# A change to a kernel

A Trainium2 kernel in raw Bass. Each change is traced through the code before it is run; then its result is given, and at the end why.

## The inputs

From the reference program:

~~~python
D_MODEL = 1024
BATCH = 1
SEQ = 512
DEPTH = 1
DEC_BATCH = 8
DEC_SEQ = 4
PAST_LEN = 4096
PAGE_SIZE = 128
N_BRANCH = 4
BRANCH_W = D_MODEL // N_BRANCH
GDN_H = 4
GDN_DK = 64
GDN_DV = BRANCH_W // GDN_H
HG_H = 4
HG_DK = 64
HG_DV = BRANCH_W // HG_H
SSD_H = 8
SSD_P = BRANCH_W // SSD_H
SSD_N = 64
SSD_G = 2
ML_H = 4
ML_DK = 64
ML_DV = BRANCH_W // ML_H
CONV_K = 4
CHUNK = 64
D_FF = -(-8 * D_MODEL // (3 * 256)) * 256
EPS = 1e-6
NEG = -1e30
GDN_CONV_W = 2 * GDN_H * GDN_DK + GDN_H * GDN_DV
SSD_CONV_W = SSD_H * SSD_P + 2 * SSD_G * SSD_N
IN_SPLITS = (GDN_CONV_W, GDN_H * GDN_DV, GDN_H, GDN_H,
             HG_H * HG_DK, HG_H * HG_DK, HG_H * HG_DV, HG_H * HG_DV,
             SSD_H * SSD_P, SSD_CONV_W, SSD_H,
             ML_H * ML_DK, ML_H * ML_DK, ML_H * ML_DV, ML_H * ML_DV, ML_H, ML_H,
             N_BRANCH * D_MODEL)
kernel_name = 'hybrid_gdn_hgrn2_ssd_mlstm_step'
~~~

## The kernel

This version passes the check below. Parts that the changes do not touch are left out, as marked.

~~~python
from contextlib import ExitStack
import numpy as np
import concourse.bass as bass
from concourse import mybir
F32 = mybir.dt.float32
F32R = mybir.dt.float32r
U32 = mybir.dt.uint32
ALU = mybir.AluOpType
ACT = mybir.ActivationFunctionType
AX = mybir.AxisListType
P = 128
# ... lines 12 to 18 stand in the diff
HN = TA // 2
NT = T // P
FF = 2816
KF = FF // P
# ... lines 23 to 25 left out
R = 4
SLOT = 2048
MIX_ORDER = [0, 1, 2, 9, 10, 4, 5, 6, 11, 12, 13]
EARLY = 2 * len(MIX_ORDER)
MIX_ORDER += [8, 14]
Z_ORDER = [3, 7]
GROUP_COLS = [0, 256, 512, 768, 1032, 1288, 1544, 1800, 2056, 2312, 2568, 2832, 3088, 3344, 3600]
C_GB, C_GA, C_DT, C_MI, C_MF, C_GATE = 1024, 1028, 2824, 3856, 3860, 3864
# ... lines 34 to 41 left out
ADA_ORDER = [0, 1, 4, 5, 2, 3, 6, 7]
# ... lines 43 to 45 left out
LAG = 8
PIECE = KF // 2 * P
# ... lines 48 to 54 stand in the diff
V_SN, V_GN, V_HN, V_MN, V_2 = 122, 124, 125, 126, 127
def host_constants():
# ... lines 57 to 76 left out
class Chain:
    def __init__(self, sem, stages):
        self.sem, self.stages = sem, stages
        self.at = {(t, name): n for n, (t, name, _) in enumerate(stages)}
    def begin(self, eng, t, name):
        n = self.at[(t, name)]
        if n:
            eng.wait_ge(self.sem, n)
    def after(self, eng, t, name):
        eng.wait_ge(self.sem, self.at[(t, name)] + 1)
# ... lines 87 to 168 left out
ADA_READ = {v: RESULT[(u, 1)] + 1 for u, (kind, v) in enumerate(SEQUENCE) if kind == "ada"}
# ... lines 170 to 210 left out
def shared_order(chains):
    free = {"pe": 0.0, "dve": 0.0, "act": 0.0}
    at = {c: 0 for c in chains}
    when = {}
    ready = {c: 0.0 for c in chains}
    out, unit, part_, evac = [], 0, 0, []
# ... lines 217 to 221 left out
    while unit < UNITS or any(at[c] < len(chains[c]) for c in chains):
# ... lines 223 to 238 left out
        late, freed = when.get(("s", NT, "s_statec")), when.get(("x", ADA_READ[6]))
        late = max(late, freed + LOADED) if late is not None and freed is not None else None
        if split < (EARLY if late is None else len(mix_tiles)):
            e, side = stage_ // 2, stage_ % 2
# ... lines 243 to 280 left out
        elif c == "x":
# ... lines 282 to 288 left out
            if part_ == PARTS[kind]:
                unit, part_ = unit + 1, 0
# ... lines 291 to 300 left out
def trunk(nc, A, O):
    ctx = ExitStack()
    with ctx:
        ctx.enter_context(nc.allow_non_contiguous_dma(reason="state vectors, a few KB"))
        def sb(name, shape):
            return ctx.enter_context(nc.sbuf_tensor(name, shape, F32))
        def sem(name):
            return ctx.enter_context(nc.semaphore(name))
        ps = ctx.enter_context(nc.psum_tensor("ps", [P, 8, 512], F32))
        cst = sb("cst", [P, K_N])
        vt = sb("vt", [P, V_2])
        mod = sb("mod", [P, 6 * KD, NB + 1])
        coef = sb("coef", [P, KD, NB + 1])
        rstd = sb("rstd", [P, TA])
        colp = sb("colp", [P, 4])
        hcol = sb("hcol", [P, 2, 6])
# ... lines 317 to 328 stand in the diff
        S_cn = sb("S_cn", [P, 2, 2, DK])
        S_c, S_n = S_cn[:, 0], S_cn[:, 1]
        Q_n = sb("Q_n", [P, 2, NB])
        eG = sb("eG", [P, 2, NB])
        eH = sb("eH", [P, 2, NB])
        eR = sb("eR", [P, 4, NB])
        twice = [("ring", [P, R, SLOT]),
# ... lines 336 to 347 stand in the diff
        ada_rows = part(4744, 2048)
        cT = part(C0 - 256, KD * 32).rearrange("p (k b) -> p k b", b=32)
        xT0 = part(0, KD * TA).rearrange("p (k n) -> p k n", n=TA)
        xT = xT0
# ... lines 352 to 375 left out
        h_lo = hT_parts[:, :, :]
        w_hi, w_lo = ([scr_parts[:, B0 + (2 * e + q) * PIECE:B0 + (2 * e + q + 1) * PIECE] for e in range(2)] for q in range(2))
        def mix_weights(i, e):
            n, c = load_of[("mixer", i // 2)], i % 2
            return (b[:, n % R, :].rearrange("p (k c) -> p k c", k=KD)[:, 4 * e:4 * e + 4, c * P:(c + 1) * P] for b in (ring, ring_parts))
        last_tile = 2 * len(MIX_ORDER) - 1
        def mix_hi(i, e):
            b = wx_hi[:, e, :] if i % 2 == 0 or i == last_tile else pj_parts[:, MO + e, 0:512]
# ... lines 384 to 390 stand in the diff
        rms = [[Er[:, :], Vr[:, :]]] + [[pj[:, f, :], pj[:, f + 1, :]] for f in (0, 2, 8)]
        gates = [pj[:, f, :] for f in GBUF] + [Er[:, :], Vr[:, :]]
        def piece(m):
# ... lines 394 to 399 left out
            if m < M_FFA:
                n, e = first["wout"] + (m - M_WOUT) // 2, m % 2
                return n, ring[:, n % R, :].rearrange("p (k c) -> p k c", k=KD)[:, :, e * P:(e + 1) * P]
            if m < M_FFB:
                n, e = first["ffa"] + (m - M_FFA) // 2, m % 2
                return n, ring[:, n % R, :].rearrange("p (k e c) -> p k e c", k=KD, e=2)[:, :, e, :]
# ... lines 406 to 413 stand in the diff
        ones = cst[:, K_ONE:K_ONE + P]
        def neg(t):
# ... lines 416 to 418 left out
        d_cst, d_vec, d_x, d_c, d_wsm, d_row, d_hist, d_st = (sem(n) for n in
            ("d_cst", "d_vec", "d_x", "d_c", "d_wsm", "d_row", "d_hist", "d_st"))
        d_q = {n: sem(f"d_q_{n}") for n in ("gdn", "hgrn", "ssd", "mlstm")}
        d_wb = [sem("d_wb0"), sem("d_wb1")]
        d_xout, d_xin = sem("d_xout"), sem("d_xin")
        d_tail_g, d_tail_s = sem("d_tail_g"), sem("d_tail_s")
        w_split_hi, w_split = sem("w_split_hi"), sem("w_split")
        w_done = sem("w_done")
        gate_read = sem("gate_read")
        act_hi, act_split = sem("act_hi"), sem("act_split")
        normed = sem("normed")
        high_done = sem("high_done")
        z_ready, rows_out = sem("z_ready"), sem("rows_out")
        q_out = {n: sem(f"q_out_{n}") for n in ("ssd", "gdn", "hgrn", "mlstm")}
        x_split_hi, x_split, x_half = sem("x_split_hi"), sem("x_split"), sem("x_half")
        h_split_hi, h_split = sem("h_split_hi"), sem("h_split")
        rms_ready, branch_ready = sem("rms_ready"), sem("branch_ready")
        merged = sem("merged")
        squared = sem("squared")
        y_ready, y_done, y_act, y_dve = (sem(n) for n in ("y_ready", "y_done", "y_act", "y_dve"))
        w_in_slot = [sem(f"w_in_slot{n}") for n in range(R)]
        w_used = sem("w_used")
        d_ada = [sem(f"d_ada{n}") for n in range(4)]
        x_turned, x_copied, x_squared, x_summed, turned = (sem(n) for n in ("x_turned", "x_copied", "x_squared", "x_summed", "turned"))
        zeroed, c_clear = sem("zeroed"), sem("c_clear")
# ... lines 444 to 449 stand in the diff
        pre = Chain(pre_s, [(0, n, e) for n, e in pre])
# ... lines 451 to 454 left out
        order = shared_order({"g": gdn.stages, "h": hgrn.stages, "s": rest.stages})
# ... lines 456 to 462 stand in the diff
        first, n = {}, 0
        for kind, count in phases:
            first[kind] = n
            n += count
        counts = dict(phases)
        window, last_unit, load_of = [("ada1", n) for n in range(4)], {}, {}
        for u, (kind, v) in enumerate(SEQUENCE):
# ... lines 470 to 474 left out
            if kind == "ada":
                for e in range(2):
# ... lines 477 to 489 stand in the diff
            sp.dma_start(xstok(pj), A["x_sample"].rearrange("b t d -> (b t) d")).then_inc(d_x, 16)
# ... lines 491 to 495 left out
            def load(kind, slot, idx):
                full = ring[:, slot, :]
                if kind in ("ada1", "ada2", "mixer", "z", "wout"):
                    src = kp({"ada1": "ada_w", "ada2": "ada_w", "mixer": "w_in", "z": "w_in", "wout": "w_out"}[kind])
                    if kind in ("mixer", "z"):
                        c0 = GROUP_COLS[(MIX_ORDER if kind == "mixer" else Z_ORDER)[idx]]
                    else:
                        c0 = {"ada1": ADA_ORDER[idx % 8] * 256, "ada2": 2048 + idx * 256}.get(kind, idx * 256)
                    dst = full.rearrange("p (k c) -> p k c", k=KD)
                    for h in range(2):
                        sp.dma_start(dst[:, 4 * h:4 * h + 4, :], src[:, 4 * h:4 * h + 4, bass.ds(c0, 256)]).then_inc(w_in_slot[slot], 16)
                elif kind == "gate":
                    dst = full.rearrange("p (k e c) -> p k e c", k=KD, e=2)
                    for e in range(2):
                        c0 = C_GATE + (2 * (idx % 2) + e) * D + idx // 2 * P
                        sp.dma_start(dst[:, :, e, :], kp("w_in")[:, :, c0:c0 + P]).then_inc(w_in_slot[slot], 16)
                elif kind == "ffa":
                    dst = full.rearrange("p (k e c) -> p k e c", k=KD, e=2)
                    for e in range(2):
                        sp.dma_start(dst[:, :, e, :], kp("ffn_w_in")[:, :, bass.ds(idx * P + e * FF, P)]).then_inc(w_in_slot[slot], 16)
                else:
                    dst = full[:, 0:11 * P].rearrange("p (k c) -> p k c", c=P)
                    e, d = idx
                    for k0, k1 in ((0, 6), (6, 11)):
                        sp.dma_start(dst[:, k0:k1, :], kp("ffn_w_out")[:, 11 * e + k0:11 * e + k1, bass.ds(d * P, P)]).then_inc(w_in_slot[slot], 16)
# ... lines 521 to 534 left out
            def slot_of(kind, idx):
                return (first[kind] + idx) % R
# ... lines 537 to 553 left out
            for at, c0, w in ((R_G, C_GA, 4), (R_S, C_DT, 8), (R_M, C_MF, 4), (R_B, C_GB, 4), (R_I, C_MI, 4)):
                sp.dma_start(wsm[:, :, at:at + w], kp("w_in")[:, :, c0:c0 + w]).then_inc(d_wsm, 16)
            for at, name, c in ((R_G, "gdn_dt_bias", 0), (R_S, "ssd_dt_bias", 0), (R_M, "ml_b_f", 0),
                                (R_G, "gdn_a_log", 1), (R_S, "ssd_a_log", 1), (R_M, "ml_b_i", 2)):
# ... lines 558 to 563 stand in the diff
                stored_at[0] += 16
            def heads(dst, S):
# ... lines 566 to 646 left out
            for idx in range(R):
                sp.wait_ge(w_split, M_GATE + 2 * (counts["gate"] - R + idx) + 2)
                load("wout", slot_of("wout", idx), idx)
                if idx % 2 == 0:
                    lift_weights(6 + idx // 2)
# ... lines 652 to 671 stand in the diff
                yt = ytok(pj, t)
                store(O[0][0, t * P:(t + 1) * P, :] if t < NT else O[1].rearrange("b t d -> (b t) d"), yt)
            sp.wait_ge(stored, stored_at[0])
# ... lines 675 to 679 left out
        def _(pool):
# ... lines 681 to 696 left out
        def _(pe):
# ... lines 698 to 756 left out
            def three(out, wh, wl, hi, lo, start, stop):
                mm(out, wh, hi, start, False)
                mm(out, wl, hi, False, False)
                return mm(out, wh, lo, False, stop)
# ... lines 761 to 1162 left out
            def rest_pe():
# ... lines 1164 to 1171 left out
                for n in range(3):
                    rest.begin(pe, PRE, f"s_rcol{n}")
                    for t in range(2 * n, min(2 * n + 2, NT + 1)):
                        c0, w = t * P, (P if t < NT else NS)
# ... lines 1176 to 1322 left out
            def product(m, bank, hi, lo, start=True, stop=True, at=None, tiles_split=None, tiles=act_split):
                pe.wait_ge(w_split, (m if at is None else at) + 1)
                wh, wl = parts(m)
                n = len(hi)
                for k in range(n):
                    if tiles_split is not None:
                        pe.wait_ge(tiles, tiles_split + k + 1)
                    for h in range(2):
                        c = slice(h * HN, (h + 1) * HN)
                        o = ps[:, bank + h, 0:HN]
                        mm(o, wh[:, k, :], hi[k][:, c], start and k == 0, False)
                        mm(o, wl[:, k, :], hi[k][:, c], False, False)
                        last = mm(o, wh[:, k, :], lo[k][:, c], False, stop and k == n - 1)
                last.then_inc(w_done, 1)
            h_parts = [h_hi[:, k, :] for k in range(KD)], [h_lo[:, k, :] for k in range(KD)]
            for k in range(M_WOUT + LAG):
# ... lines 1339 to 1349 left out
                if k >= M_GATE + LAG:
# ... lines 1351 to 1356 left out
                    if j >= 2:
                        pe.wait_ge(lin_read, j - 1)
# ... lines 1359 to 1363 left out
            pe.drain().then_inc(mid_s, 1)
            mid.begin(pe, 0, "ss2")
            for j in range(KD):
                if j >= 2:
                    pe.wait_ge(tile_read, tiles_before["wout"] + j - 1)
                product(M_WOUT + j, 2 * (j % 2), m_hi, m_lo, tiles_split=0 if j == 0 else None)
# ... lines 1370 to 1385 stand in the diff
                for e in range(2):
                    wh, wl = parts(M_FFA + e)
                    for h in range(2):
                        c = slice(h * HN, (h + 1) * HN)
                        last = three(ps[:, 4 * e + h, 0:HN], wh[:, k, :], wl[:, k, :], h_hi[:, k, c], h_lo[:, k, c], k == 0, k == KD - 1)
# ... lines 1391 to 1400 stand in the diff
                for e in range(2):
                    c = slice(11 * e, 11 * e + 11)
# ... lines 1403 to 1409 stand in the diff
            sum_squares(0, 1)
            def turn(t, bank, k0=0):
# ... lines 1412 to 1419 left out
            pe.drain().then_inc(mid_s, 1)
            pe.wait_ge(tile_read, tiles_before["ffb"] + KD)
# ... lines 1422 to 1433 left out
        def _(act):
# ... lines 1435 to 1456 left out
            two = lambda b: b.rearrange("p (h n) -> p h n", h=2)
            def weights_high(i, e):
                raw, _ = mix_weights(i, e)
# ... lines 1460 to 1482 left out
            def read_group(g):
# ... lines 1484 to 1493 left out
                else:
                    c0 = 16 + 4 * v
# ... lines 1496 to 1566 left out
            def rest_act():
# ... lines 1568 to 1589 left out
                for n, f in enumerate(CONV_S):
                    rest.begin(act, PRE, f"s_silu{n}")
                    act.activation(pj[:, f, :], s_acc[:, 544 * (n % 2):544 * (n % 2 + 1)], ACT.Silu).then_inc(rest_s, 1)
# ... lines 1593 to 1600 left out
            for chain, t, name, engine in order:
# ... lines 1602 to 1605 left out
                elif engine == "act":
                    next(gens[chain])
# ... lines 1608 to 1615 stand in the diff
            high(0)
            hgrn.after(act, PAIRS[-1], "h_outc1")
            high(1)
            def z_out(m):
                act.wait_ge(w_done, m + 1)
                act.wait_ge(q_out[("gdn", "hgrn")[m // 2]], 64)
                act.activation(two(pj[:, Z_TILES[m], :]), ps[:, 2 * (m % 2):2 * (m % 2) + 2, 0:HN], ACT.Copy).then_inc(gate_read, 1)
            def gate_out(k):
                act.wait_ge(w_done, M_GATE + k + 1)
                if k >= len(gates):
                    act.wait_ge(lin_read, k - len(gates) + 1)
                act.activation(two(gates[k % len(gates)]), ps[:, 2 * (k % 2):2 * (k % 2) + 2, 0:HN], ACT.Sigmoid).then_inc(gate_read, 1)
            def merged_high(d):
                act.wait_ge(merged, d + 1)
                act.activation(m_hi[d], merged_t(pj, d), ACT.Copy).then_inc(act_hi, 1)
# ... lines 1631 to 1654 left out
            for z in (GZ, GZ + 1, HG, HG + 1):
                act.activation(pj[:, z, :], pj[:, z, :], ACT.Silu).then_inc(z_ready, 1)
# ... lines 1657 to 1667 left out
            act.wait_ge(lin_done, 4 * KD - 3)
            merged_high(6)
# ... lines 1670 to 1706 stand in the diff
                w = P if t < NT else NS
                act.wait_ge(y_done, t + 1)
                act.activation(ytok(pj, t)[:, 0:512], ps[0:w, Y_BANK[t], :], ACT.Identity, scale=coef[0:w, 0, t:t + 1]).then_inc(y_act, 1)
        @block.vector
        def _(dve):
            MUL, ADD, SUB = ALU.mult, ALU.add, ALU.subtract
# ... lines 1713 to 1728 left out
            def done(chain):
                dve.drain().then_inc(chain.sem, 1)
# ... lines 1731 to 1740 left out
            for d in range(KD):
                dve.wait_ge(x_copied, d + 1)
                dve.tensor_tensor(hT[:, d, :], xT0[:, d, :], xT0[:, d, :], MUL).then_inc(x_squared, 1)
            def ada_bias(c0, c1):
                return vt[:, V_ADAB + c0:V_ADAB + c1].unsqueeze(2).to_broadcast([P, c1 - c0, 9])
            def first_modulation(k0):
                for c in (k0, KD + k0):
                    tt(mod[:, c:c + 4, :], ps[:, 2 + k0 // 4, c * 9:(c + 4) * 9].rearrange("p (c b) -> p c b", b=9), ada_bias(c, c + 4), ADD)
                coefficients(V_N1, 0, k0, k0 + 4)
# ... lines 1750 to 1763 stand in the diff
                dve.wait_ge(x_split_hi, 2 * i + e + 1)
                dve.tensor_tensor(lo, raw, mix_hi(i, e).bitcast(F32), SUB).then_inc(x_split, 1)
# ... lines 1766 to 1769 left out
            for k0 in (0, 4):
# ... lines 1771 to 1776 left out
                dve.wait_ge(h_split_hi, tile_count(k0) - 1)
                dve.tensor_tensor(h_lo[:, k0:k0 + 4, T:TA], hT[:, k0:k0 + 4, T:TA], h_hi[:, k0:k0 + 4, T:TA].bitcast(F32), SUB).then_inc(h_split, 1)
# ... lines 1779 to 1803 left out
            two = lambda b: b.rearrange("p (h n) -> p h n", h=2)
# ... lines 1805 to 2049 left out
            def gdn_dve():
                yield from gdn_pre()
                for t in PAIRS:
# ... lines 2053 to 2076 left out
                    for q in range(2):
                        own = cols[:, t:t + 2, 0, T_G + q:T_G + 4:2].unsqueeze(3).to_broadcast([P, 2, 2, DK])
                        side = lambda x: x[:, q * 256:(q + 1) * 256].rearrange("m (j p l) -> m j p l", j=2, p=2)
# ... lines 2080 to 2128 left out
            def hgrn_dve():
                yield from hgrn_pre()
                for t in PAIRS:
# ... lines 2132 to 2139 left out
                    def level_diff(n):
                        s = LEVELS[n]
                        x, e = (b.rearrange("k p (b i) -> k p b i", i=2 * s) for b in (g, E_))
                        mid = x[:, :, :, s - 1:s].to_broadcast([P, 2, w // (2 * s), s])
# ... lines 2144 to 2361 left out
            def low(m, at=None):
                _, src = piece(m)
                hi, lo = parts(m)
                dve.wait_ge(w_split_hi, (m if at is None else at) + 1)
                dve.tensor_tensor(lo, src, hi.bitcast(F32), SUB).then_inc(w_split, 1)
# ... lines 2367 to 2426 left out
            def residual(pieces, d, c0):
                par = d % 2
# ... lines 2429 to 2436 left out
                dve.drain().then_inc(tile_read, 1)
# ... lines 2438 to 2449 left out
                        dve.drain()
            for d in range(KD):
# ... lines 2452 to 2492 stand in the diff
                    low(M_FFB + 2 * d + 2)
                    low(M_FFB + 2 * d + 3)
                residual(M_FFB + 2 * d + 2, d, 40)
                square(d)
                dve.drain()
                dve.tensor_scalar(xT[:, d, :], xT[:, d, :], vt[:, V_NF + d:V_NF + d + 1], None, MUL).then_inc(y_ready, 1)
# ... lines 2499 to 2503 left out
            for t in range(NT + 1):
                w = P if t < NT else NS
                dve.wait_ge(y_done, t + 1)
                dve.tensor_scalar(ytok(pj, t)[:, 512:1024], ps[0:w, Y_BANK[t] + 1, :], coef[0:w, 0, t:t + 1], None, MUL).then_inc(y_dve, 1)
# ... lines 2508 to 2511 left out
    at = NT * D + 2 * D + (idx - R) * SLOT
# ... lines 2513 to 2555 left out
~~~

## The check

Each version is built for the chip and then run in the instruction-level simulator with its race detector on. The run must end, and the outputs must be finite and agree with the reference within bounds. A version can fail by a data race, a semaphore race, a deadlock, NaN or inf, wrong values, a read of memory that it has not written, or a refusal by the build. The simulator fills memory that was never written with NaN and refuses most reads of bytes that still belong to an earlier tile.

## Change 1, to the kernel above

~~~diff
--- before.py
+++ after.py
@@ -12,7 +12,8 @@
 D = 1024
 KD = D // P
 T = 512
-B0, C0, SCR = 5120, 8704, 11264
+B0, C0, SCR = 5120, 8704, 11520
+W0, WD = 4352, 1024
 NB, ND = 8, 4
 NS = NB * ND
 TA = T + NS
@@ -48,7 +49,10 @@
 M_GATE = len(Z_TILES)
 M_WOUT = M_GATE + 4 * KD
 M_FFA = M_WOUT + KD
-M_FFB = M_FFA + 2 * KF
+CL = 3
+SU = KF - CL
+M_FFB = M_FFA + 2 * CL
+LAST_UNIT = 7 * (SU - 1)
 K_ID, K_B64, K_ONE, K_NEGS, K_RST, K_OWN, K_SGN, K_SUM = 0, 128, 256, 384, 416, 960, 968, 969
 K_M64, K_NEG64, K_ID64, K_N = 978, 1362, 1426, 1490
 V_ADAB, V_N1, V_N2, V_NF, V_GCW, V_GCB, V_SCW, V_SCB, V_1 = 0, 48, 56, 64, 72, 96, 102, 118, 122
@@ -317,12 +321,9 @@
         dcol = sb("dcol", [P, 2])
         hrow = sb("hrow", [P, 264])
         cols = sb("cols", [P, NT + 1, 4, NCOL])
-        Rr = sb("Rr", [P, TA])
         Er = sb("Er", [P, TA])
         Vr = sb("Vr", [P, TA])
         pair_buf = (Er, Vr)
-        MTr = sb("MTr", [P, TA])
-        kg = sb("kg", [P, 2, TA])
         S_g = sb("S_g", [P, 2, DK])
         S_h = sb("S_h", [P, 2, DK])
         S_s = sb("S_s", [P, 4, 32])
@@ -336,12 +337,15 @@
                  ("hT", [P, KD, TA]),
                  ("pj", [P, 30, TA]),
                  ("scr", [P, SCR]),
-                 ("high", [P, KD, TA])]
+                 ("high", [P, KD, TA]),
+                 ("kg", [P, 2, TA]),
+                 ("MTr", [P, TA]),
+                 ("Rr", [P, TA])]
         guards = [nc.sbuf_tensor(name, shape, F32) for name, shape in twice]
-        ring, hT, pj, scr, _ = (g.__enter__() for g in guards)
+        ring, hT, pj, scr, _, kg, MTr, Rr = (g.__enter__() for g in guards)
         for g in reversed(guards):
             g.__exit__(None, None, None)
-        ring_parts, hT_parts, pj_parts, scr_parts, h_hi = (ctx.enter_context(nc.sbuf_tensor(name + "_parts", shape, F32R)) for name, shape in twice)
+        ring_parts, hT_parts, pj_parts, scr_parts, h_hi, kg_parts, MTr_parts, Rr_parts = (ctx.enter_context(nc.sbuf_tensor(name + "_parts", shape, F32R)) for name, shape in twice)
         x_out = nc.dram_tensor("x_scratch", [P, KD * TA], F32, kind="Internal").ap()
         def part(at, n):
             return scr[:, at:at + n]
@@ -384,7 +388,8 @@
             return b.rearrange("p (k c) -> p k c", c=P)
         m_hi = [pj_parts[:, f, :] for f in MERGED_HI]
         m_lo = [pj_parts[:, f, :] for f in MERGED]
-        f_hi = [pj_parts[:, i, :] for i in range(8)] + [h_hi[:, i, :] for i in range(8)] + [h_lo[:, i, :] for i in range(KF - 16)]
+        f_hi = ([pj_parts[:, i, :] for i in range(4)] + [h_hi[:, i, :] for i in range(4)] + [h_lo[:, i, :] for i in range(4)]
+                + [pj_parts[:, i, :] for i in range(4, 8)] + [h_hi[:, i, :] for i in range(4, 8)] + [h_lo[:, i, :] for i in range(4, 6)])
         f_lo = [pj_parts[:, 8 + i, :] for i in range(KF)]
         wb_slot = [kg[:, :, :].rearrange("p a n -> p (a n)")[:, 0:KD * P].rearrange("p (n c) -> p n c", c=P),
                    pj[:, 22:24, :].rearrange("p a n -> p (a n)")[:, 0:KD * P].rearrange("p (n c) -> p n c", c=P)]
@@ -406,8 +411,41 @@
             n = first["ffb"] + m - M_FFB
             return n, ring[:, n % R, 0:PIECE].rearrange("p (k c) -> p k c", c=P)
         def parts(m):
-            n = KD if m < M_FFB else KF // 2
-            return (b[m % 2][:, 0:n * P].rearrange("p (k c) -> p k c", c=P) for b in (w_hi, w_lo))
+            if m < M_WOUT:
+                return (b[m % 2][:, 0:KD * P].rearrange("p (k c) -> p k c", c=P) for b in (w_hi, w_lo))
+            if m < M_FFB:
+                at = W0 + WD * ((0, 3)[m % 2] if m < M_FFA else (0, 5, 3)[(m - M_FFA) % 3])
+                where = ((at, KD * P), (at + WD, KD * P))
+            else:
+                where = (((W0 + 4 * WD, PIECE), (W0 + 4 * WD + PIECE, PIECE)), ((W0, PIECE), (W0 + PIECE, PIECE)))[m % 2]
+            return (scr_parts[:, at:at + n].rearrange("p (k c) -> p k c", c=P) for at, n in where)
+        def double(s, j, f32=False):
+            at = W0 + WD * ((5 * s + j) % 7)
+            return (scr if f32 else scr_parts)[:, at:at + WD].rearrange("p (k c) -> p k c", c=P)
+        A_HIGH, S_LOW, S_HIGH, S4_BOTH, B_HIGH = range(5)
+        lower, upper = slice(0, 4), slice(4, 8)
+        def raw_unit(s, parts=False):
+            n = first["ffa"] + CL + s
+            return n, (ring_parts if parts else ring)[:, n % R, :].rearrange("p (k e c) -> p k e c", k=KD, e=2)
+        hn = pj[:, 22:30, :]
+        halves = (slice(0, HN), slice(HN, TA))
+        quarter = lambda t: t.rearrange("p a n -> p (a n)").rearrange("p (k n) -> p k n", n=HN)
+        T2_raw, T1_raw = quarter(pj[:, 2:4, :]), quarter(pj[:, 6:8, :])
+        T4_raw = [b[:, :].rearrange("p (k n) -> p k n", n=HN) for b in (MTr, Rr)]
+        T3_raw = hn[:, lower, halves[1]]
+        T2_hi, T2_lo, T1_hi, T1_lo = (quarter(pj_parts[:, at:at + 2, :]) for at in (0, 2, 4, 6))
+        T4_hi = quarter(kg_parts[:, :, :])
+        T4_lo = [b[:, :].rearrange("p (k n) -> p k n", n=HN) for b in (MTr_parts, Rr_parts)]
+        T3_hi, T3_lo = h_hi[:, lower, halves[1]], h_lo[:, lower, halves[1]]
+        first_copy, side = rstd[:, halves[0]], rstd[:, halves[1]]
+        def sw_banks(s):
+            return (2, 3, 6, 7) if s % 2 == 0 else (0, 1, 4, 5)
+        def sw_gate(s):
+            return pair_buf[(s + 1) % 2]
+        def s4_raw(s):
+            if s == 0:
+                return pj[:, 26, 0:512].rearrange("p (k c) -> p k c", c=P)
+            return double(s, S4_BOTH, True)[:, upper, :]
         ident = cst[:, K_ID:K_ID + P]
         sum_groups = cst[:, K_SUM:K_SUM + NB + 1]
         b64 = cst[:, K_B64:K_B64 + P]
@@ -444,6 +482,9 @@
         x_done, x_read = sem("x_done"), sem("x_read")
         tile_read = sem("tile_read")
         lin_done, lin_read = sem("lin_done"), sem("lin_read")
+        raw_ready, t_ready, t_high, t_split = (sem(n) for n in ("raw_ready", "t_ready", "t_high", "t_split"))
+        op_sum, op_high, op_split, op_done = (sem(n) for n in ("op_sum", "op_high", "op_split", "op_done"))
+        first_copied, side_read, silu_done, f_done = (sem(n) for n in ("first_copied", "side_read", "silu_done", "f_done"))
         stored = sem("stored")
         pre_s, gdn_s, hgrn_s, rest_s, mid_s = sem("pre"), sem("gdn"), sem("hgrn"), sem("rest"), sem("mid")
         pre = [("silc", "act"), ("ct", "pe"), ("ctc", "dve"), ("xc", "act"), ("rs1", "act"), ("norm1", "act")]
@@ -456,7 +497,7 @@
         mid = [("mod2", "dve")]
         for n in range(4):
             mid += [(f"o_sq{n}", "dve"), (f"o_ss{n}", "pe"), (f"o_rs{n}", "act")]
-        mid += [("up", "pe"), ("upc", "dve"), ("ss2", "pe"), ("rs2", "act"), ("ffa", "pe"), ("ffac", "dve"), ("ss3", "pe"),
+        mid += [("up", "pe"), ("upc", "dve"), ("ss2", "pe"), ("rs2", "act"), ("ss3", "pe"),
                 ("rs3", "act"), ("cols3", "pe"), ("colc3", "dve")]
         mid = Chain(mid_s, [(0, n, e) for n, e in mid])
         phases = [("ada1", 4), ("window", len(MIX_ORDER) + 16), ("z", len(Z_ORDER)), ("gate", 16), ("wout", 4), ("ffa", 22), ("ffb", 16)]
@@ -477,13 +518,14 @@
                     load_of[("ada2", 2 * v + e)] = len(window)
                     window.append(("ada2", 2 * v + e))
                     last_unit[("ada2", 2 * v + e)] = RESULT[(u, 1)]
-        tiles_before = {"wout": 0, "ffa": 8, "ffb": 30}
+        tiles_before = {"wout": 0, "ffa": KD, "ffb": KD + CL}
         def landed(eng, slot, n):
             if isinstance(n, int):
                 eng.wait_ge(w_in_slot[slot], 32 * (n // R + 1))
             else:
                 eng.wait_ge(w_in_slot[slot], n * (32 // R) + (32 - slot * (32 // R)))
         block = ctx.enter_context(nc.Block())
+        stored_early = 0
         @block.sync
         def _(sp):
             sp.dma_start(xtok(pj), A["x_prompt"][0].rearrange("(a p) d -> p a d", p=P)).then_inc(d_x, 16)
@@ -558,6 +600,7 @@
                 w = A[name].shape[1]
                 sp.dma_start(colp[at:at + w, c:c + 1], A[name].rearrange("o h -> h o")).then_inc(d_row, 16)
             sp.dma_start(hrow[64:68, 0:NB * 5:5], A["state_mlstm_m"][0].rearrange("b h -> h b")).then_inc(d_st, 16)
+            nonlocal stored_early
             stored_at = [0]
             def store(dst, src):
                 sp.dma_start(dst, src).then_inc(stored, 16)
@@ -652,20 +695,20 @@
             for idx in range(R):
                 sp.wait_ge(w_split, M_WOUT + 2 * idx + 2)
                 load("ffa", slot_of("ffa", idx), idx)
-            with sp.Fori(0, 4) as i:
-                for r in range(R):
-                    sp.wait_ge(w_split, i * (2 * R) + (M_FFA + 2 * r + 2))
-                    load("ffa", slot_of("ffa", r), i * R + (R + r))
-            for idx in range(5 * R, counts["ffa"]):
-                sp.wait_ge(w_split, M_FFA + 2 * (idx - R) + 2)
+            for idx in range(R, counts["ffa"]):
+                if idx - R < CL:
+                    sp.wait_ge(w_split, M_FFA + 2 * (idx - R) + 2)
+                else:
+                    sp.wait_ge(op_done, 7 * (idx - R - CL) + 6)
                 load("ffa", slot_of("ffa", idx), idx)
             for idx in range(R):
-                sp.wait_ge(w_split, M_FFB - 2 * (R - idx) + 2)
+                sp.wait_ge(op_done, 7 * (SU - R + idx) + 6)
                 load("ffb", slot_of("ffb", idx), (idx % 2, idx // 2))
             with sp.Fori(0, 3) as i:
                 for r in range(R):
                     sp.wait_ge(w_split, i * R + (M_FFB + r + 1))
                     load("ffb", slot_of("ffb", r), (r % 2, i * 2 + (2 + r // 2)))
+            stored_early = stored_at[0]
             for t in range(NT + 1):
                 sp.wait_ge(y_act, t + 1)
                 sp.wait_ge(y_dve, t + 1)
@@ -1370,16 +1413,15 @@
             for n in range(2):
                 sum_squares(n, 0)
             pe.drain().then_inc(mid_s, 1)
-            mid.begin(pe, 0, "ffa")
             pe.wait_ge(act_split, KD + 1)
             def ffa(idx, par):
                 later = not isinstance(idx, int) or idx >= 2
                 if later:
                     pe.wait_ge(tile_read, idx + (tiles_before["ffa"] - 1))
-                product(M_FFA, 2 * par, *h_parts, at=idx * 2 + M_FFA)
+                product(M_FFA + 2 * idx, 2 * par, *h_parts)
                 if later:
                     pe.wait_ge(lin_read, idx + (4 * KD - 1))
-                product(M_FFA + 1, 4 + 2 * par, *h_parts, at=idx * 2 + (M_FFA + 1))
+                product(M_FFA + 2 * idx + 1, 4 + 2 * par, *h_parts)
             pe.wait_ge(w_split, M_FFA + 2)
             for k in range(KD):
                 pe.wait_ge(act_split, KD + 2 + k)
@@ -1391,10 +1433,44 @@
                     if k == KD - 1:
                         last.then_inc(w_done, 1)
             ffa(1, 1)
-            with pe.Fori(0, KF // 2 - 1) as i:
-                for r in range(2):
-                    ffa(i * 2 + (2 + r), r)
-            pe.drain().then_inc(mid_s, 1)
+            ffa(2, 0)
+            def seventh(bank, w, w_low, b, b_low, start):
+                o = ps[:, bank, 0:HN]
+                for k in range(4):
+                    last = three(o, w[:, k, :], w_low[:, k, :], b(k), b_low(k), start and k == 0, k == 3)
+                last.then_inc(op_done, 1)
+            def unit(s):
+                b0, b1, b2, b3 = sw_banks(s)
+                _, low_ = raw_unit(s, True)
+                a_hi, s_lo, s_hi, s4, b_hi = (double(s, j) for j in range(5))
+                at = lambda t: lambda k: t[:, k, :]
+                of_h = lambda k0, c: ((lambda k: h_hi[:, k0 + k, c]), (lambda k: h_lo[:, k0 + k, c]))
+                pe.wait_ge(op_split, 5 * s + 1)
+                if s < 2:
+                    pe.wait_ge(tile_read, tiles_before["ffa"] + s + 2)
+                    pe.wait_ge(lin_read, 4 * KD + s + 2)
+                else:
+                    pe.wait_ge(silu_done, 2 * (s - 2) + 1)
+                seventh(b0, a_hi[:, lower, :], low_[:, lower, 0, :], *of_h(0, halves[0]), True)
+                pe.wait_ge(op_split, 5 * s + (4 if s else 2))
+                pe.wait_ge(t_split, 1)
+                if s >= 2:
+                    pe.wait_ge(side_read, 4 * (s - 1))
+                seventh(b1, s_hi[:, upper, :], s_lo[:, upper, :], at(T2_hi), at(T2_lo), True)
+                if s == 0:
+                    pe.wait_ge(op_split, 3)
+                    pe.wait_ge(t_split, 5)
+                seventh(b3, b_hi[:, lower, :], low_[:, lower, 1, :], at(T3_hi), at(T3_lo), True)
+                seventh(b2, s_hi[:, lower, :], s_lo[:, lower, :], at(T1_hi), at(T1_lo), True)
+                pe.wait_ge(op_split, 5 * s + 5)
+                pe.wait_ge(first_copied, s + 1)
+                seventh(b0, a_hi[:, upper, :], low_[:, upper, 0, :], *of_h(4, halves[0]), False)
+                pe.wait_ge(side_read, 4 * s + 1)
+                seventh(b3, b_hi[:, upper, :], low_[:, upper, 1, :], at(T4_hi), lambda k: T4_lo[k // 2][:, k % 2, :], False)
+                pe.wait_ge(side_read, 4 * s + 2)
+                seventh(b2, s4[:, lower, :], s4[:, upper, :], *of_h(4, halves[1]), False)
+            for s in range(SU):
+                unit(s)
             def ffb(d, par, kind):
                 if kind == "later":
                     pe.wait_ge(tile_read, d + (tiles_before["ffb"] - 1))
@@ -1403,7 +1479,7 @@
                     product(M_FFB + e, 2 * par, f_hi[c], f_lo[c], e == 0, e == 1, at=d * 2 + (M_FFB + e),
                             tiles_split=2 * KD + 1 + 11 * e if kind == "first" else None)
             for d in range(2):
-                pe.wait_ge(tile_read, tiles_before["ffb"] + (d - 1))
+                pe.wait_ge(f_done, SU - 1 + d)
                 ffb(d, d, "first" if d == 0 else "second")
             for d in range(2, KD):
                 ffb(d, d % 2, "later")
@@ -1608,8 +1684,12 @@
             def high(m, at=None, n_at=None):
                 n, src = piece(m)
                 landed(act, n % R, n if n_at is None else n_at)
-                if m >= 2:
-                    act.wait_ge(w_done, (m if at is None else at) + (-1))
+                if m < M_FFA and m >= 2:
+                    act.wait_ge(w_done, m - 1)
+                elif M_FFA <= m < M_FFB:
+                    act.wait_ge(w_done, (M_FFA - 1, M_FFA - 8, M_FFA, M_FFA + 1, M_FFA + 2, M_FFA + 3)[m - M_FFA])
+                elif at is not None:
+                    act.wait_ge(w_done, at + (-1))
                 hi, _ = parts(m)
                 act.activation(hi, src, ACT.Copy).then_inc(w_split_hi, 1)
             rest.after(act, NT, "m_normc")
@@ -1670,37 +1750,116 @@
             merged_high(7)
             for j in range(KD):
                 high(M_WOUT + j + 2)
+            high(M_FFA + 2)
             rsqrt(mid, "rs2", two(rstd[:, :]), ps[:, 4:6, 0:HN], 1.0 / D)
             act.wait_ge(normed, KD + 3)
-            act.activation(h_hi[:, :, T:TA], hT[:, :, T:TA], ACT.Copy).then_inc(high_done, 1)
+            act.activation(h_hi[:, :, T:TA], hn[:, :, T:TA], ACT.Copy).then_inc(high_done, 1)
             for k in range(KD):
                 act.wait_ge(normed, KD + k + 4)
-                act.activation(h_hi[:, k, 0:T], hT[:, k, 0:T], ACT.Identity, bias=mod[:, 24 + k, 0:1]).then_inc(high_done, 1)
-            def ff_act(i, r, last=False):
-                e = r % 2
-                m = M_FFA + 2 * ((r + 1) % R) if not last else M_FFB
-                for q in range(2):
-                    at = i * 2 + (M_FFA + 2 + q)
-                    high(m + q, at=at, n_at=i + (first["ffa"] + 1) if not last else None)
-                    if q == 0:
-                        act.wait_ge(w_done, i * 2 + (M_FFA + 1))
-                        act.wait_ge(lin_read, i + (4 * KD - 1))
-                        act.activation(two(pair_buf[e][:, :]), ps[:, 2 * e:2 * e + 2, 0:HN], ACT.Silu).then_inc(tile_read, 1)
-            with act.Fori(0, KF // R) as i:
-                for r in range(R):
-                    ff_act(i * R + r, r)
-            ff_act(KF - 2, 0)
-            for k in range(8):
+                act.activation(h_hi[:, k, 0:T], hn[:, k, 0:T], ACT.Identity, bias=mod[:, 24 + k, 0:1]).then_inc(high_done, 1)
+            for k in range(KD):
+                act.wait_ge(act_split, KD + 2 + k)
+                act.activation(hn[:, k, 0:T], hn[:, k, 0:T], ACT.Identity, bias=mod[:, 24 + k, 0:1]).then_inc(raw_ready, 1)
+            def silu(i):
+                e = i % 2
+                act.wait_ge(w_done, i * 2 + (M_FFA + 1))
+                act.wait_ge(lin_read, i + (4 * KD - 1))
+                act.activation(two(pair_buf[e][:, :]), ps[:, 2 * e:2 * e + 2, 0:HN], ACT.Silu).then_inc(tile_read, 1)
+            def freed(s, j):
+                if s > 1 or s == 1 and j >= 2:
+                    back, op = ((2, 7), (2, 6), (1, 5), (1, 4), (1, 4))[j]
+                    act.wait_ge(op_done, 7 * (s - back) + op)
+                elif s == 1:
+                    act.wait_ge(w_done, M_FFA + 5)
+                else:
+                    act.wait_ge(w_done, (M_FFA + 4, M_FFA + 4, M_FFA, M_FFA + 6, M_FFA + 6)[j])
+            def high_a(s):
+                n, raw = raw_unit(s)
+                landed(act, n % R, n)
+                freed(s, A_HIGH)
+                act.activation(double(s, A_HIGH), raw[:, :, 0, :], ACT.Copy).then_inc(op_high, 1)
+            def high_b(s):
+                _, raw = raw_unit(s)
+                act.wait_ge(op_sum, 3 * s + 2)
+                freed(s, B_HIGH)
+                act.activation(double(s, B_HIGH), raw[:, :, 1, :], ACT.Copy).then_inc(op_high, 1)
+            def high_s4(s):
+                act.wait_ge(op_sum, 3 * s + 3)
+                freed(s, S4_BOTH)
+                act.activation(double(s, S4_BOTH)[:, lower, :], s4_raw(s), ACT.Copy).then_inc(op_high, 1)
+            def high_s(s):
+                act.wait_ge(op_sum, 3 * s + 1)
+                freed(s, S_HIGH)
+                act.activation(double(s, S_HIGH), double(s, S_LOW, True), ACT.Copy).then_inc(op_high, 1)
+            def copy_first(s):
+                act.wait_ge(op_done, 7 * s + 1)
+                if s:
+                    act.wait_ge(side_read, 4 * (s - 1) + 1)
+                act.activation(first_copy, ps[:, sw_banks(s)[0], 0:HN], ACT.Copy).then_inc(first_copied, 1)
+            def silu_a(s):
+                act.wait_ge(op_done, 7 * s + 5)
+                if s >= 2:
+                    act.wait_ge(f_done, s - 1)
+                else:
+                    act.wait_ge(lin_read, 4 * KD + s + 2)
+                act.activation(sw_gate(s)[:, halves[0]], ps[:, sw_banks(s)[0], 0:HN], ACT.Silu).then_inc(silu_done, 1)
+            def silu_b(s):
+                act.wait_ge(side_read, 4 * s + 4)
+                act.activation(sw_gate(s)[:, halves[1]], sw_gate(s)[:, halves[1]], ACT.Silu).then_inc(silu_done, 1)
+            silu(0)
+            high(M_FFA + 3)
+            high(M_FFA + 4)
+            act.wait_ge(t_ready, 1)
+            act.activation(T2_hi, T2_raw, ACT.Copy).then_inc(t_high, 1)
+            act.activation(T1_hi, T1_raw, ACT.Copy).then_inc(t_high, 1)
+            silu(1)
+            high(M_FFA + 5)
+            for n in range(2):
+                act.activation(T4_hi[:, 2 * n:2 * n + 2, :], T4_raw[n], ACT.Copy).then_inc(t_high, 1)
+            high_a(0)
+            high_s(0)
+            silu(2)
+            high_b(0)
+            act.wait_ge(t_ready, 2)
+            act.activation(T3_hi, T3_raw, ACT.Copy).then_inc(t_high, 1)
+            high_s4(0)
+            for s in range(SU):
+                if s:
+                    silu_b(s - 1)
+                if s + 1 < SU:
+                    high_a(s + 1)
+                copy_first(s)
+                if s + 1 < SU:
+                    high_b(s + 1)
+                    high_s4(s + 1)
+                    silu_a(s)
+                    high_s(s + 1)
+            def f_high(k):
                 act.activation(f_hi[k], pj[:, 8 + k, :], ACT.Copy).then_inc(act_hi, 1)
-            ff_act(KF - 1, 1, last=True)
-            mid.after(act, 0, "ffac")
-            for k in range(8, KF):
-                act.activation(f_hi[k], pj[:, 8 + k, :], ACT.Copy).then_inc(act_hi, 1)
+            act.wait_ge(op_done, LAST_UNIT)
+            high(M_FFB)
+            act.wait_ge(f_done, SU - 1)
+            act.wait_ge(op_done, LAST_UNIT + 2)
+            for k in range(4):
+                f_high(k)
+            act.wait_ge(op_done, LAST_UNIT + 3)
+            for k in range(4, 6):
+                f_high(k)
+            silu_a(SU - 1)
+            for k in range(6, 11):
+                f_high(k)
+            silu_b(SU - 1)
+            act.wait_ge(op_done, LAST_UNIT + 7)
+            high(M_FFB + 1)
+            for k in range(11, KF):
+                if k == KF - 1:
+                    act.wait_ge(f_done, SU)
+                f_high(k)
             with act.Fori(0, 3) as i:
                 for r in range(R):
                     high(M_FFB + (2 + r) % R, at=i * R + (M_FFB + 2 + r), n_at=i * R + (first["ffb"] + 2 + r))
             for q in range(2):
-                high(M_FFB + 14 + q)
+                high(M_FFB + 14 + q, at=M_FFB + 14 + q, n_at=first["ffb"] + 14 + q)
             rsqrt(mid, "rs3", two(rstd[:, :]), ps[:, 4:6, 0:HN], 1.0 / D)
             mid.after(act, 0, "colc3")
             for t in range(NT + 1):
@@ -1750,14 +1909,14 @@
             def coefficients(w0, c0, a=0, b=KD):
                 ts(coef[:, a:b, :], mod[:, c0 + KD + a:c0 + KD + b, :], 1.0, None, ADD)
                 tt(coef[:, a:b, :], coef[:, a:b, :], vt[:, w0 + a:w0 + b].unsqueeze(2).to_broadcast([P, b - a, 9]), MUL)
-            def normalise_samples(x, c0, a=0, b=KD):
-                hs = hT[:, a:b, T:TA]
+            def normalise_samples(x, c0, a=0, b=KD, out=hT):
+                hs = out[:, a:b, T:TA]
                 h4 = hs.rearrange("p k (b t) -> p k b t", t=ND)
                 tt(hs, x[:, a:b, T:TA], rstd[:, T:TA].unsqueeze(1).to_broadcast([P, b - a, NS]), MUL)
                 tt(h4, h4, coef[:, a:b, 1:9].unsqueeze(3).to_broadcast([P, b - a, NB, ND]), MUL)
                 dve.tensor_tensor(h4, h4, mod[:, c0 + a:c0 + b, 1:9].unsqueeze(3).to_broadcast([P, b - a, NB, ND]), ADD)
-            def normalise(x, k):
-                dve.scalar_tensor_tensor(out=hT[:, k, 0:T], in0=x[:, k, 0:T], scalar=coef[:, k, 0:1], in1=rstd[:, 0:T],
+            def normalise(x, k, out=hT):
+                dve.scalar_tensor_tensor(out=out[:, k, 0:T], in0=x[:, k, 0:T], scalar=coef[:, k, 0:1], in1=rstd[:, 0:T],
                                          op0=MUL, op1=MUL).then_inc(normed, 1)
             def weights_low(i, e):
                 raw, lo = mix_weights(i, e)
@@ -2452,41 +2611,160 @@
                 low(M_WOUT + d + 2)
                 residual(M_WOUT + d + 1, d, 16)
                 square(d)
+            low(M_FFA + 2)
             coefficients(V_N2, 24)
             mid.after(dve, 0, "rs2")
-            normalise_samples(xT, 24)
+            normalise_samples(xT, 24, out=hn)
             dve.drain().then_inc(normed, 1)
-            normalise(xT, 0)
+            normalise(xT, 0, hn)
             dve.wait_ge(high_done, 1)
-            dve.tensor_tensor(h_lo[:, :, T:TA], hT[:, :, T:TA], h_hi[:, :, T:TA].bitcast(F32), SUB).then_inc(act_split, 1)
+            dve.tensor_tensor(h_lo[:, :, T:TA], hn[:, :, T:TA], h_hi[:, :, T:TA].bitcast(F32), SUB).then_inc(act_split, 1)
             for k in range(KD):
                 if k + 1 < KD:
-                    normalise(xT, k + 1)
+                    normalise(xT, k + 1, hn)
                 dve.wait_ge(high_done, k + 2)
-                dve.scalar_tensor_tensor(out=h_lo[:, k, 0:T], in0=hT[:, k, 0:T], scalar=mod[:, 24 + k, 0:1],
+                dve.scalar_tensor_tensor(out=h_lo[:, k, 0:T], in0=hn[:, k, 0:T], scalar=mod[:, 24 + k, 0:1],
                                          in1=h_hi[:, k, 0:T].bitcast(F32), op0=ADD, op1=SUB).then_inc(act_split, 1)
-            def ff_dve(i, r, last=False):
-                e = r % 2
-                m = M_FFA + 2 * ((r + 1) % R) if not last else M_FFB
-                low(m, at=i * 2 + (M_FFA + 2))
-                low(m + 1, at=i * 2 + (M_FFA + 3))
+            def ff_join(i):
+                e = i % 2
                 dve.wait_ge(tile_read, i + (tiles_before["ffa"] + 1))
                 dve.wait_ge(w_done, i * 2 + (M_FFA + 2))
-                out = pj[:, 8 + i, :] if isinstance(i, int) else pj[:, bass.ds(i + 8, 1), :].rearrange("p o n -> p (o n)")
+                out = pj[:, 8 + i, :]
                 dve.tensor_tensor(two(out), two(pair_buf[e][:, :]), ps[:, 4 + 2 * e:6 + 2 * e, 0:HN], MUL).then_inc(lin_read, 1)
-            with dve.Fori(0, KF // R) as i:
-                for r in range(R):
-                    ff_dve(i * R + r, r)
+            def freed(s, j):
+                if s > 1 or s == 1 and j >= 2:
+                    back, op = ((2, 7), (2, 6), (1, 5), (1, 4), (1, 4))[j]
+                    dve.wait_ge(op_done, 7 * (s - back) + op)
+                elif s == 1:
+                    dve.wait_ge(w_done, M_FFA + 5)
+                else:
+                    dve.wait_ge(w_done, (M_FFA + 4, M_FFA + 4, M_FFA, M_FFA + 6, M_FFA + 6)[j])
+            def sums(s):
+                n, raw = raw_unit(s)
+                s_raw = double(s, S_LOW, True)
+                landed(dve, n % R, n)
+                freed(s, S_LOW)
+                dve.tensor_tensor(s_raw[:, lower, :], raw[:, lower, 1, :], raw[:, upper, 1, :], ADD)
+                dve.drain()
+                dve.tensor_tensor(s_raw[:, upper, :], s_raw[:, lower, :], raw[:, lower, 0, :], SUB).then_inc(op_sum, 1)
+                dve.tensor_tensor(raw[:, lower, 1, :], raw[:, lower, 0, :], raw[:, lower, 1, :], SUB).then_inc(op_sum, 1)
+            def sum_4(s):
+                _, raw = raw_unit(s)
+                if s:
+                    freed(s, S4_BOTH)
+                dve.drain()
+                dve.tensor_tensor(s4_raw(s), raw[:, upper, 0, :], double(s, S_LOW, True)[:, upper, :], SUB).then_inc(op_sum, 1)
+            def low_a(s, half, n):
+                _, raw = raw_unit(s)
+                _, out = raw_unit(s, True)
+                dve.wait_ge(op_high, 4 * s + n)
+                dve.tensor_tensor(out[:, half, 0, :], raw[:, half, 0, :], double(s, A_HIGH, True)[:, half, :], SUB).then_inc(op_split, 1)
+            def low_b(s, n):
+                _, raw = raw_unit(s)
+                _, out = raw_unit(s, True)
+                dve.wait_ge(op_high, 4 * s + n)
+                dve.tensor_tensor(out[:, :, 1, :], raw[:, :, 1, :], double(s, B_HIGH, True), SUB).then_inc(op_split, 1)
+            def low_s4(s, n):
+                if s == 0:
+                    freed(s, S4_BOTH)
+                dve.wait_ge(op_high, 4 * s + n)
+                dve.tensor_tensor(double(s, S4_BOTH)[:, upper, :], s4_raw(s), double(s, S4_BOTH, True)[:, lower, :], SUB).then_inc(op_split, 1)
+            def low_s(s, n):
+                dve.wait_ge(op_high, 4 * s + n)
+                dve.tensor_tensor(double(s, S_LOW), double(s, S_LOW, True), double(s, S_HIGH, True), SUB).then_inc(op_split, 1)
+            out_tile = lambda s: pj[:, 8 + CL + s, :]
+            def second_side(s):
+                dve.wait_ge(first_copied, s + 1)
+                dve.wait_ge(op_done, 7 * s + 2)
+                dve.tensor_tensor(side, first_copy, ps[:, sw_banks(s)[1], 0:HN], ADD)
+            def third_side(s):
+                dve.wait_ge(op_done, 7 * s + 3)
+                dve.drain()
+                dve.tensor_tensor(out_tile(s)[:, halves[1]], side, ps[:, sw_banks(s)[3], 0:HN], ADD).then_inc(side_read, 1)
+            def up_second(s):
+                dve.wait_ge(op_done, 7 * s + 4)
+                dve.drain()
+                o = out_tile(s)[:, halves[1]]
+                dve.tensor_tensor(o, o, ps[:, sw_banks(s)[2], 0:HN], ADD).then_inc(side_read, 1)
+            def up_first(s):
+                dve.wait_ge(op_done, 7 * s + 6)
+                dve.tensor_tensor(out_tile(s)[:, halves[0]], side, ps[:, sw_banks(s)[3], 0:HN], ADD).then_inc(side_read, 1)
+            def gate_second(s):
+                dve.wait_ge(op_done, 7 * s + 7)
+                dve.tensor_tensor(sw_gate(s)[:, halves[1]], side, ps[:, sw_banks(s)[2], 0:HN], ADD).then_inc(side_read, 1)
+            def gate_times_up(s):
+                dve.wait_ge(silu_done, 2 * s + 2)
+                o = out_tile(s)
+                dve.tensor_tensor(o, o, sw_gate(s)[:, :], MUL).then_inc(f_done, 1)
             def ff_low(k):
                 dve.wait_ge(act_hi, KD + k + 1)
                 dve.tensor_tensor(f_lo[k], pj[:, 8 + k, :], f_hi[k].bitcast(F32), SUB).then_inc(act_split, 1)
-            ff_dve(KF - 2, 0)
-            for k in range(8):
+            ff_join(0)
+            low(M_FFA + 3)
+            low(M_FFA + 4)
+            dve.wait_ge(raw_ready, KD)
+            dve.tensor_tensor(T1_raw, hn[:, lower, halves[1]], hn[:, lower, halves[0]], SUB)
+            dve.drain()
+            dve.tensor_tensor(T2_raw, hn[:, upper, halves[1]], T1_raw, SUB)
+            dve.wait_ge(stored, stored_early)
+            dve.drain()
+            for n in range(2):
+                i = dve.tensor_tensor(T4_raw[n], hn[:, 4 + 2 * n:6 + 2 * n, halves[0]], T2_raw[:, 2 * n:2 * n + 2, :], SUB)
+            dve.drain().then_inc(t_ready, 1)
+            dve.tensor_tensor(T3_raw, hn[:, upper, halves[1]], hn[:, lower, halves[1]], SUB).then_inc(t_ready, 1)
+            dve.wait_ge(t_high, 2)
+            dve.tensor_tensor(T2_lo, T2_raw, T2_hi.bitcast(F32), SUB).then_inc(t_split, 1)
+            dve.tensor_tensor(T1_lo, T1_raw, T1_hi.bitcast(F32), SUB).then_inc(t_split, 1)
+            ff_join(1)
+            low(M_FFA + 5)
+            sums(0)
+            sum_4(0)
+            low_a(0, lower, 1)
+            low_s(0, 2)
+            dve.wait_ge(t_high, 4)
+            for n in range(2):
+                dve.tensor_tensor(T4_lo[n], T4_raw[n], T4_hi[:, 2 * n:2 * n + 2, :].bitcast(F32), SUB).then_inc(t_split, 1)
+            ff_join(2)
+            low_b(0, 3)
+            dve.wait_ge(t_high, 5)
+            dve.tensor_tensor(T3_lo, T3_raw, T3_hi.bitcast(F32), SUB).then_inc(t_split, 1)
+            low_s4(0, 4)
+            low_a(0, upper, 4)
+            for s in range(SU):
+                prepare = s + 1 < SU
+                if s:
+                    gate_second(s - 1)
+                if prepare:
+                    sums(s + 1)
+                    low_a(s + 1, lower, 1)
+                second_side(s)
+                if s:
+                    gate_times_up(s - 1)
+                third_side(s)
+                if prepare:
+                    sum_4(s + 1)
+                    up_second(s)
+                    low_b(s + 1, 2)
+                    low_s4(s + 1, 3)
+                    up_first(s)
+                    low_s(s + 1, 4)
+                    low_a(s + 1, upper, 4)
+            s = SU - 1
+            up_second(s)
+            dve.wait_ge(op_done, LAST_UNIT + 5)
+            low(M_FFB)
+            for k in range(4):
                 ff_low(k)
-            ff_dve(KF - 1, 1, last=True)
-            mid.begin(dve, 0, "ffac")
-            done(mid)
-            for k in range(8, KF):
+            up_first(s)
+            for k in range(4, 6):
+                ff_low(k)
+            gate_second(s)
+            for k in range(6, 11):
+                ff_low(k)
+            dve.drain()
+            gate_times_up(s)
+            low(M_FFB + 1)
+            for k in range(11, KF):
                 ff_low(k)
             for d in range(KD):
                 if d < KD - 1:
~~~

### Trace

1. The diff in order.
   - SCR grows by 256 words. W0=4352 and WD=1024 are new. CL=3, SU=19, M_FFB=M_FFA+6, LAST_UNIT=126.
   - kg, MTr and Rr gain F32R aliases, and f_hi is reordered.
   - `parts` moves wout, ffa and ffb splits into seven scr slots; views for T1..T4, S and raw units are added.
   - New semaphores: raw_ready, t_*, op_*, first_copied, side_read, silu_done, f_done. The mid stages ffa/ffac go.
   - SP paces ffa/ffb loads by op_done. PE, ACT and DVE run three plain ffa units, then 19 units of seven products each.
   - hn (pj 22:30) replaces hT as the normalised input.

2. Space. kg, MTr and Rr keep their sizes; scr grows 1 KiB per partition. 4352+7*1024=11520=SCR, and xT ends at 8*544=4352, so the slots miss xT. The full SBUF total cannot be formed because allocations are left out.

3. Is the algebra right? With A11=raw[lower,0], A12=raw[upper,0], A21=raw[lower,1] and A22=raw[upper,1], `sums` gives S1=A21+A22, S2=S1-A11, S3=A11-A21; `sum_4` gives A12-S2. T1=B12-B11, T2=B22-T1, T3=B22-B12, T4=B21-T2. The products are A11B11 (b0), S2T2 (b1), S3T3 (b3), S1T1 (b2), then A12B21 onto b0, A22T4 onto b3, S4B22 onto b2. Up-second = b0+b1+b3+b2 after four products, up-first = side+b3 after six, gate-second = side+b2 after seven. These are Winograd's C22, C21, C12, with C11 in b0. The signs hold, T4 being negated and added.

4. Do the seven slots recycle safely? (5s+j)%7 was last used by index 5s+j-7. A_HIGH(s) follows S4(s-2), last read by op 7. S_LOW follows B_HIGH(s-2), op 6. S_HIGH follows A_HIGH(s-1), op 5. S4 follows S_LOW(s-1), op 4. B_HIGH follows S_HIGH(s-1), op 4. The table `((2,7),(2,6),(1,5),(1,4),(1,4))` is exactly this. At s=0, slots 0,1 follow M_FFA+3 (w_done M_FFA+4), and slots 3,4 follow M_FFA+5 (M_FFA+6). At s=1, slots 5,6 follow M_FFA+4 (w_done M_FFA+5). All match.

5. Entry to the slots. M_WOUT (even) writes 4352..6400 while odd M_WOUT-1 may still read 7936..8960 and 9344..10368: disjoint. M_WOUT+1 writes 7424..9472 after w_done M_WOUT. M_FFA+1 writes 9472..11520 after w_done M_FFA-8=M_WOUT, so all gate products are done. Older tenants of 4352..5120 other than `ada_rows`, and those of the top words, are in left-out lines; nothing printed shows one live.

6. Split counts. ACT's op_high order is a,s,b,s4 at s=0 and a,b,s4,s later; DVE waits 1,2,3,4,4 and then 1,2,3,4,4 in matching order. op_split at s=0 is A-lower, S, B, S4, A-upper; PE waits 1,2,3,5. Later it is A-lower, B, S4, S, A-upper; PE waits 5s+1, 5s+4, 5s+5. Every operand is covered. t_split reaches 1 with T2 and 5 with T3, also right.

7. Does T3 overwrite h while PE still reads it? T3_hi and T3_lo lie in h lower, second half. ACT reaches T3_hi after `high_b(0)`, whose freed waits w_done M_FFA+6. DVE reaches T3_lo after `ff_join(2)`, also M_FFA+6. Later products read only h lower first half and h upper, so the overwrite is safe.

8. hn. `s4_raw(0)` takes pj 26, an hn tile, after T4 and T3 read it, with a drain between. ACT's in-place bias waits act_split KD+2+k, after DVE read that tile. T1..T3 wait raw_ready 8. T1 to T2 and T2 to T4 are separated by drains. MTr/Rr are written after `stored_early`, set by the SP body, which is printed ahead of the vector body.

9. PSUM. Unit 0 uses 2,3,6,7, left by ffa(1): tile_read 10 and lin_read 34 cover silu(1) and ff_join(1). Unit 1 uses 0,1,4,5: 11 and 35. Unit 9 waits silu_done 15, which is silu_a(7), then side_read 32, which is gate_second(7). Op 5 waits first_copied before adding to b0; op 6 waits side_read 4s+1; op 7 waits 4s+2. The Trainium skill's PSUM page says engines collide per bank × quadrant even at other columns; each reader finishes before PE returns to its bank.

10. Same-engine data. `sums` drains before reading S1, `third_side` before side, `up_second` before its own output. `gate_times_up` waits silu_done 2s+2, which follows side_read 4s+4, so up_first and gate_second are complete. The Vector page warns that DRAIN timing is no visibility fence; here explicit drains or semaphores stand between each producer and reader. low_a overwrites raw words that sums reads earlier in the same queue, a write after a read; the skill states strict FIFO for that engine.

11. Can the loop lock up? Trip s=5. DVE: gate_second(4) needs op 7 of unit 4, which needs side_read 18, earlier. sums(6) needs unit 4 op 6. second_side needs first_copied 6; ACT gets there after silu_b(4) (side_read 20, just given) and high_a(6). high_b(6) needs unit 5 op 4, which needs no later DVE work. sum_4 follows op 4, then high_s4, silu_a (op 5), high_s; DVE low_s follows. No cycle.

12. Last trip, s=18. Its slots are 6,0,1,2,3. high(M_FFB) writes 8448..9856, slots 4 and 5, after op_done 126. Its low part reaches slot 6 after op 131. M_FFB+1 writes slots 0..2 after 133. f_hi 0..3 replace T2 after op 128; 4,5 replace h_hi 0,1 after op 129; 6..11 come after op 131; 12 onward after 133. Tile 29 waits f_done 19.

13. ffb. ffb(0) takes banks 0,1 after f_done 18; ffb(1) takes 2,3 after 19. tile_read base 11=8+3, w_done base M_FFB from six ffa products, act_split from 2KD+1: all agree. ffb load 0 shares unit 15's ring slot and waits 7*15+6. The last unit's ring slot is reloaded after op 132, whose successor reads nothing in the ring. mid's removed pair leaves ss3 behind rs2; the first ffa still follows rs2 through act_split KD+1.

14. No fault is found on the printed lines. The riskiest access is the T3 overwrite of h lower, closed by w_done M_FFA+6; next is slot reuse, closed by the freed table. What remains is the hidden SBUF total and old tenants of the widened scr range. The forecast is a pass.

Verdict before the run: it passes the check (chance of passing: 80 in 100).

### Result

The version read memory that it had not written, or went out of bounds.

~~~text
RuntimeError: Attempt to read data for sbuf tensor scr (id: 29) accessed memory that's potentially conflicting with
  - scr_parts (line 348, 
~~~

## Trying a fix

The message, cut after "(line 348,", says that a read named through `scr` met bytes held by `scr_parts`, the F32R tensor entered on line 348 over the same addresses. `high_a`, `high_b`, `high_s` and `high_s4` write their high parts through `double(s, j)`, hence `scr_parts`. Then `low_a`, `low_b`, `low_s` and `low_s4`, all new, read them through `double(s, j, True)`, hence `scr`; `low_a(0, lower, 1)` comes first. The order of events is right; the name is wrong. The repair must read through the tensor that wrote, viewed as F32, as `low` does with `hi.bitcast(F32)`. All four reads need it. `S_LOW` and `s4_raw` are written through `scr` before those F32 reads and overwritten through `scr_parts` only afterwards, so they stay.

~~~diff
--- before.py
+++ after.py
@@ -2659,18 +2659,18 @@
                 _, out = raw_unit(s, True)
                 dve.wait_ge(op_high, 4 * s + n)
-                dve.tensor_tensor(out[:, half, 0, :], raw[:, half, 0, :], double(s, A_HIGH, True)[:, half, :], SUB).then_inc(op_split, 1)
+                dve.tensor_tensor(out[:, half, 0, :], raw[:, half, 0, :], double(s, A_HIGH)[:, half, :].bitcast(F32), SUB).then_inc(op_split, 1)
             def low_b(s, n):
                 _, raw = raw_unit(s)
                 _, out = raw_unit(s, True)
                 dve.wait_ge(op_high, 4 * s + n)
-                dve.tensor_tensor(out[:, :, 1, :], raw[:, :, 1, :], double(s, B_HIGH, True), SUB).then_inc(op_split, 1)
+                dve.tensor_tensor(out[:, :, 1, :], raw[:, :, 1, :], double(s, B_HIGH).bitcast(F32), SUB).then_inc(op_split, 1)
             def low_s4(s, n):
                 if s == 0:
                     freed(s, S4_BOTH)
                 dve.wait_ge(op_high, 4 * s + n)
-                dve.tensor_tensor(double(s, S4_BOTH)[:, upper, :], s4_raw(s), double(s, S4_BOTH, True)[:, lower, :], SUB).then_inc(op_split, 1)
+                dve.tensor_tensor(double(s, S4_BOTH)[:, upper, :], s4_raw(s), double(s, S4_BOTH)[:, lower, :].bitcast(F32), SUB).then_inc(op_split, 1)
             def low_s(s, n):
                 dve.wait_ge(op_high, 4 * s + n)
-                dve.tensor_tensor(double(s, S_LOW), double(s, S_LOW, True), double(s, S_HIGH, True), SUB).then_inc(op_split, 1)
+                dve.tensor_tensor(double(s, S_LOW), double(s, S_LOW, True), double(s, S_HIGH).bitcast(F32), SUB).then_inc(op_split, 1)
             out_tile = lambda s: pj[:, 8 + CL + s, :]
             def second_side(s):
~~~

Each high part is now written and read under `scr_parts`, with the same addresses, shapes and values, and no count or space total moves. The remaining `scr` reads in the slots, of `S_LOW` and `s4_raw`, follow `scr` writes. Slices of an F32R view are already bitcast this way for `T4_hi`. The remaining risk is a later race or wrong value in the 19 units that the refused read hid; the printed waits show none. Chance of passing: 86 in 100.

The patched version failed with a data race.

~~~text
RaceCondition: Single-core race (core 0)
WRITE(scr_parts) without proper synchronization with prior op READ(scr) which is DVE instruction #898, but this WRITE is only synchronized with DVE instructions through #897.
Prior Instruction I-13533 : DVE TensorTensor out=[dt.float32@pj_set+14144:[[16320, 128], [1, 512]]] in=[dt.float32@ring_set+5120:[[8192, 128], [256, 4], [1, 128]], dt.float32@scr_set+5888:[[11520, 128], [1, 512]]] op=AluOpType.subtract  update:S[op_sum]++1
Current Instruction I-13537 : DVE TensorTensor wait:S[op_high]>=2 out=[dt.float32r@scr_parts_set+5376:[[11520, 128], [1, 1024]]] in=[dt.float32@scr_set+5376:[[11520, 128], [1, 1024]], dt.float32@scr_parts_set+6400:[[11520, 128], [1, 1024]]] op=AluOpType.subtract  update:S[op_split]++1
~~~

### A second try, on top of the first

The refused `scr` read is gone, and a race that it hid now shows. The prior DVE operation is `sum_4(0)`: it writes pj 26 (14144 = 26*544) and reads the upper half of `S_LOW` at 5888. The current one is `low_s(0, 2)`, rewriting 5376..6400. Its `op_high` 2 comes from `high_s(0)`, which waits only for `op_sum` 1, before `sum_4`; synchronisation stops at #897. Step 10 let queue order cover such a write after a read, but the check wants a drain or semaphore. `low_a(s + 1, lower, 1)` has the same slip: it rewrites raw words that the last two operations of `sums` read, while `high_a` waits for no `op_sum`. Both functions need a drain before the write; the other printed splits already have a drain or semaphore path.

~~~diff
--- before.py
+++ after.py
@@ -2659,4 +2659,5 @@
                 _, out = raw_unit(s, True)
                 dve.wait_ge(op_high, 4 * s + n)
+                dve.drain()
                 dve.tensor_tensor(out[:, half, 0, :], raw[:, half, 0, :], double(s, A_HIGH)[:, half, :].bitcast(F32), SUB).then_inc(op_split, 1)
             def low_b(s, n):
@@ -2672,4 +2673,5 @@
             def low_s(s, n):
                 dve.wait_ge(op_high, 4 * s + n)
+                dve.drain()
                 dve.tensor_tensor(double(s, S_LOW), double(s, S_LOW, True), double(s, S_HIGH).bitcast(F32), SUB).then_inc(op_split, 1)
             out_tile = lambda s: pj[:, 8 + CL + s, :]
~~~

Each drain puts every earlier DVE read, `sum_4` and `sums` included, before the in-place write. Drains change no semaphore count and wait only on earlier DVE work, so no new cycle arises. `side` is rewritten after `first_copied`, which follows `silu_b(s - 1)` and so `gate_second(s - 1)`. The main risk is an unseen race or wrong value in the later units or the ffb entry, which no run has reached. Chance of passing: 77 in 100.

The patched version passed the check.

The run confirms the renamed reads and added drains together, no drain alone; the patched version was not run on a chip. It cures both faults but over-orders. Try 1's "the printed waits show none" missed `low_s(0, 2)`. Its sentence that `s4_raw` is written through `scr` does not hold at unit 0: there `s4_raw(0)` is a view of `pj`, and that read needs no change either. Try 2's "Both functions need a drain" is false: the drain in `low_a(0, lower, 1)` already stands between `sum_4(0)` and `low_s(0, 2)`. The upper-half drain in `low_a` is redundant too: its wait on `op_high` follows `high_s4`, which waits for the `op_sum` of `sum_4`.

## Why change 1 failed

Bytes belong to the tensor name that last wrote them; the rule comes from the check's refusal. Before the change, `low` read `hi.bitcast(F32)`, a view of the writing tensor, so its aliases were safe. The four bitcast operands name the same addresses and the same bits as the refused reads, so on a chip they change nothing: that part is for the checker only.

The second fault has its own rule, borne out by the race report: a DVE write over words that an earlier DVE instruction reads needs a drain, or a semaphore path that includes that reader. Queue order is not counted, and `op_high` helps only if ACT had waited for the reader. At unit 0 `low_s` lacked such a path. From unit 1 on the drain in `up_second(s)` supplies it for `low_s(s + 1, 4)`, but nothing supplied it for the lower half of `low_a` after the last two instructions of `sums`. No run reached that later case without its drain. No run here shows whether a chip would lose data on either overwrite; the race is what the check reports.

The trace in hindsight. Step 6 stopped short. Its counts are right, but it said "Every operand is covered" after counting only `op_high` and `op_split`. It never compared the writer's name with the reader's. The definition `(scr if f32 else scr_parts)` beside `double(s, A_HIGH, True)` in `low_a` shows the mismatch. Step 4 examined the slots by address only, so it missed this too. Step 14 is then false: "No fault is found on the printed lines", when both the write and the read are printed.

Step 10 closed the overwrite of raw words in `low_a` with "strict FIFO". The second run refused that reasoning for the same kind of pair, `sum_4(0)` and `low_s(0, 2)`, which step 10 did not list. The question to ask of each in-place split was which drain, or which counted semaphore, follows the last read. The `low_a` case in the later units has not been run on its own.

Step 12 misread `range(6, 11)`: `f_hi` 6 to 10 follow op 131, and 11 onward follow 133. The error is harmless.

To carry over. When a change splits values in place through two tensors over the same bytes, check for every read that it uses the name of the last writer, with a bitcast for dtype, as well as its wait; and check for every overwrite that a drain or a counted semaphore follows the last read, on the same engine too.
